# A change to a kernel

A Trainium2 kernel in raw Bass. Each change is traced through the code before it is run; then its result is given, and at the end why.

## The inputs

From the reference program:

~~~python
D_MODEL = 1024
BATCH = 1
SEQ = 512
DEPTH = 2
N_EVEN = (DEPTH + 1) // 2
N_ODD = DEPTH // 2
D_FF = 2816
RMS_EPS = 1e-6
ROPE_THETA = 10000.0
GLA_HEADS = 4
GLA_DK = 64
GLA_DV = 128
GLA_GATE_RANK = 16
GLA_GATE_TAU = 16.0
GLA_CHUNK = 64
POOL_WINDOWS = (2, 4, 8, 16)
POOL_GROUPS = 4
POOL_GROUP_DIM = 128
POOL_DIM = POOL_GROUPS * POOL_GROUP_DIM
ATT_HEADS = 8
ATT_KV_HEADS = 2
ATT_HEAD_DIM = 128
IDX_HEADS = 4
IDX_DIM = 64
TOPK_MAX = 256
Q_BLOCK = 128
EVEN_SIZES = (GLA_HEADS * GLA_DK, GLA_HEADS * GLA_DK, GLA_HEADS * GLA_DV, GLA_HEADS * GLA_DV, GLA_GATE_RANK, POOL_DIM)
EVEN_IN = sum(EVEN_SIZES)
EVEN_SPLITS = tuple(int(s) for s in np.cumsum(EVEN_SIZES)[:-1])
EVEN_MIX = GLA_HEADS * GLA_DV + POOL_DIM
ODD_SIZES = (ATT_HEADS * ATT_HEAD_DIM, ATT_KV_HEADS * ATT_HEAD_DIM, ATT_KV_HEADS * ATT_HEAD_DIM, IDX_HEADS * IDX_DIM, IDX_DIM, IDX_HEADS)
ODD_IN = sum(ODD_SIZES)
ODD_SPLITS = tuple(int(s) for s in np.cumsum(ODD_SIZES)[:-1])
CHUNK = 64
def setup_inputs(seed=0):
    out = dict(first_inputs(seed))
    for name, value in second_inputs(seed + 1).items():
        if name != "x":
            out[name + "_2"] = value
    return out
def setup_inputs(seed=0):
    import zlib
    import numpy as np
    out = dict(_drawn_inputs(seed))
    spreads = {}
    factors = {'ffn1_norm': 3.213,
     'ffn2_norm': 4.175,
     'gla_out_norm': 14.901,
     'pool_scale': 10.645,
     'final_norm': 2.782,
     'ada_b_2': 3.18,
     'a_norm_w_2': 3.113,
     'b_qn_w_2': 8.0,
     'b_kn_w_2': 8.0}
    for name, (base, spread) in spreads.items():
        noise = np.random.default_rng([zlib.crc32(name.encode()), seed]).standard_normal(out[name].shape)
        drawn = base * np.exp(spread * noise) if base else spread * noise
        out[name] = __import__('jax').numpy.asarray(drawn.astype(out[name].dtype))
    for name, factor in factors.items():
        out[name] = (out[name] * factor).astype(out[name].dtype)
    return out
~~~

## The kernel

This version passes the check below. Parts that the changes do not touch are left out, as marked.

~~~python
from contextlib import ExitStack
import concourse.bass as bass
from concourse import mybir
ALU = mybir.AluOpType
ACT = mybir.ActivationFunctionType
AX = mybir.AxisListType
F32 = mybir.dt.float32
F32R = mybir.dt.float32r
I32 = mybir.dt.int32
P = 128
T = 512
D = 1024
KT = D // P
TT = T // P
FF = 2816
# ... lines 16 to 19 left out
ROPE_THETA = 10000.0
# ... lines 21 to 23 left out
GLA_HEADS, GLA_DK, GLA_CHUNK, GLA_TAU = 4, 64, 64, 16.0
GLA_CH = T // GLA_CHUNK
POOL_GROUPS = 4
ATT_HEADS, ATT_KV, ATT_DH = 8, 2, 128
IDX_HEADS, IDX_DIM, TOPK = 4, 64, 128
# ... lines 29 to 32 left out
INV_BLOCK = 16
INV_PART = 64
RAW, SPLIT, BANKS = 4, 4, 4
AHEAD = 3
# ... lines 37 to 55 left out
        first = BASE[f"ffn{f}"][0] + AHEAD
# ... lines 57 to 63 left out
class Steps:
    def __init__(self, sem, names, lead=0):
        self.sem, self.names, self.n, self.lead = sem, list(names), len(names), lead
        self.at = {name: k + 1 + lead for k, name in enumerate(self.names)}
        assert len(self.at) == self.n
        self.next = 0
    def done(self, name):
        assert self.names[self.next % self.n] == name, (name, self.names[self.next % self.n])
        self.next += 1
        return self.sem, 1
    def after(self, name, turn=0):
        return self.sem, turn * self.n + self.at[name]
    def turns_before(self, turn):
        return self.sem, turn * self.n + self.lead
def col(i, n=1, step=T):
    return bass.ds(i * step, n * step)
def first_and_second_block(nc, a, out):
    with ExitStack() as ctx:
        def sem(name):
            return ctx.enter_context(nc.semaphore(name))
# ... lines 84 to 96 left out
        def tile(name, k, n=1, dt=F32):
            assert k + n <= 48
            return nc.alloc_sbuf_tensor_at(name, [P, n * T], dt, offset=arena + k * T * 4)
# ... lines 100 to 103 left out
        sq = [tile(f"sq{k}", 46 + k) for k in range(2)]
# ... lines 105 to 113 left out
        not_above, in_block, off_block = sb("not_above", P), sb("in_block", P), sb("off_block", P)
# ... lines 115 to 134 left out
        bank = [ctx.enter_context(nc.psum_tensor(f"bank{k}", [P, T], F32)) for k in range(8)]
# ... lines 136 to 140 left out
        tile_free = sem("tile_free")
# ... lines 142 to 161 left out
        block = ctx.enter_context(nc.Block())
        pe_, act_, dve_, pool_, sp_ = nc.tensor, nc.scalar, nc.vector, nc.gpsimd, nc.sync
        def load_raw(sp, raw, src, i=0, n=0, cols=(0, P), kts=KT):
            sp.wait_ge(w_lo_done, raw + 1 + i * n)
            dst = w_raw[raw % RAW].rearrange("p (k c) -> p k c", c=P)[:, 0:kts, cols[0]:cols[1]]
            sp.dma_start(dst, src).then_inc(w_loaded[raw % RAW], 16)
        def load(sp, b, src, i=0, n=0, cols=(0, P), kts=KT):
            load_raw(sp, raw_of(b), src, i, n, cols, kts)
        def load_parts(sp, b, before, parts):
            raw = raw_of(b)
            sp.wait_ge(w_lo_done, raw + 1)
            for k, (src, (c0, c1)) in enumerate(parts):
                dst = w_raw[raw % RAW].rearrange("p (k c) -> p k c", c=P)[:, :, c0:c1]
# ... lines 175 to 181 left out
        def split_hi(act, b, i=0, n=0, raws=None):
            raw = raw_of(b)
            act.wait_ge(*loaded(raw, i, n if raws is None else raws))
            act.wait_ge(block_done, b + 1 + i * n)
            act.activation(w_hi[b % SPLIT][:], w_raw[raw % RAW][:], ACT.Copy).then_inc(w_hi_done, 1)
        def split_lo(dve, b, i=0, n=0):
            dve.wait_ge(w_hi_done, b + 1 + i * n)
            s = b % SPLIT
            dve.tensor_tensor(w_lo[s][:], w_raw[raw_of(b) % RAW][:], w_hi[s][:].bitcast(F32), ALU.subtract).then_inc(w_lo_done, 1)
        def products(pe, b, out, rhs_hi, rhs_lo, kts, first, last, i=0, n=0, part=None, parts=2, raws=None, low=None):
# ... lines 192 to 207 left out
        def weight_cols(w, i, k0=0, k1=KT):
# ... lines 209 to 223 left out
        def project_pe(pe, run, b0, t0, count, r=None, begun=0):
# ... lines 225 to 246 left out
        def first_product(pe, run, b0, t0, count=1):
# ... lines 248 to 269 left out
        def down_act(act, b0, kts, after, begun=0):
# ... lines 271 to 287 left out
        def down_dve(dve, b0, t0, kts, scale, after=None, begun=0):
# ... lines 289 to 392 left out
            def after(k):
                fold_hi(act, gain, k, ready, count0)
                square_act(act, r, k, ready, count0)
            return after
        def fold_dve(dve, gain, run, ready, count0):
            def after(k):
                dve.wait_ge(ready, count0 + k)
                dve.wait_ge(x_hi_done, KT * run + k + 1)
                x = slice(k * T, k * T + T)
                dve.scalar_tensor_tensor(x_lo[:, x], hres[:, x], gain[:, k:k + 1], x_hi[:, x].bitcast(F32),
                                         ALU.mult, ALU.subtract).then_inc(x_ready, 1)
# ... lines 404 to 450 left out
        def ffn_sp(sp, f, wi, wo, behind=None):
            b0, _ = BASE[f"ffn{f}"]
            def own(o, i=0, n=0, raws=0):
                src = weight_cols(wi, bass.ds(i * (n // 2 * P) + o // 2 * P + o % 2 * FF, P))
                load_raw(sp, raw_of(b0 + o), src, i, raws)
# ... lines 456 to 517 left out
        def ffn_pe(pe, f, run, r, begun=0):
# ... lines 519 to 564 left out
        def ffn_dve(dve, f, r, after, first=None):
# ... lines 566 to 599 left out
        class Gla:
# ... lines 601 to 613 left out
            e_mid, e_end, e_all, end = ([gla_cols[:, (2 * k + m) * GLA_CH:(2 * k + m + 1) * GLA_CH] for m in range(2)] for k in range(4))
# ... lines 615 to 791 left out
        def gla_act(act, r, after):
# ... lines 793 to 798 left out
            for m in range(2):
                gb = par[:, R_GATEB + m:R_GATEB + m + 1]
# ... lines 801 to 849 left out
            def high(h):
                act.wait_ge(*G.dve.after(f"og{h}" if h < 4 else f"pw{h - 4}"))
                act.activation(h_hi[:, h * T:h * T + T], G.out(h)[:], ACT.Copy).then_inc(*s.done(f"hi{h}"))
# ... lines 853 to 876 left out
        def gla_dve(dve, r, after):
# ... lines 878 to 925 left out
            def masked(h):
                dve.wait_ge(*G.pe.after(f"sc{h}"))
                halves = [P, TT, 2, GLA_CHUNK]
# ... lines 929 to 988 left out
        def gla_pool(pool):
# ... lines 990 to 994 left out
            for g in (3, 2, 1, 0):
                pool.wait_ge(*gla_taken(f"u{g}"))
                src = G.u[g]
                for d in range(g + 1):
                    w, dst = 2 ** d, G.win[d % 2]
# ... lines 1000 to 1002 left out
                    src = dst
# ... lines 1004 to 1016 left out
        class Dsa:
            b0, t0 = BASE["dsa"]
            kk, wi, qi = tile("dsa_kk", 8), tile("dsa_wi", 9), [tile(f"dsa_qi{m}", 10 + m) for m in range(2)]
# ... lines 1020 to 1181 left out
        def dsa_act(act, r, after):
# ... lines 1183 to 1195 left out
            def relus(t):
                for h in range(IDX_HEADS):
                    act.wait_ge(*S.pe.after(f"is{t}{h}"))
                    n = IDX_HEADS * (t - 1) + h
                    if n >= 2:
                        tt, hh = divmod(n - 2, IDX_HEADS)
# ... lines 1202 to 1231 left out
            def high(n):
                t, _, g, _ = dsa_unit(n * DSA_GROUP)
                act.wait_ge(*H.pe.after(f"pv{n * DSA_GROUP + DSA_GROUP - 1}"))
                act.activation(by_heads(h_hi, t, g), heads3(dsa_out(n)), ACT.Copy).then_inc(*H.act.done(f"hi{n}"))
# ... lines 1236 to 1249 left out
        def dsa_dve(dve, r, after):
# ... lines 1251 to 1282 left out
            first, own, upper = bank[S.t0 % BANKS], slice(0, 64), slice(64, P)
# ... lines 1284 to 1356 left out
        def dsa_pool(pool):
# ... lines 1358 to 1389 left out
            for u in H.units:
                x = S.p[u % 4][:, 0:dsa_unit(u)[3]]
# ... lines 1392 to 1397 stand in the diff
            return [f"{n}_{h}" for n in names for h in range(2)]
        class Gdn:
# ... lines 1400 to 1407 stand in the diff
            qT, kT, k_tok, gates = tile("gdn_qT", 16), [tile(f"gdn_kT{h}", (17, 14)[h]) for h in range(2)], tile("gdn_k_tok", 20), tile("gdn_gates", 21)
            zs = [tile(f"gdn_zs{h}", 18 + h) for h in range(2)]
            v_tok, kdec, qdec, attnT, E, Pw, W1, W2, W3, W5 = (
                [tile(f"gdn_{n}{h}", 23 + 10 * h + k) for h in range(2)]
                for k, n in enumerate(("v_tok", "kdec", "qdec", "attnT", "E", "P", "W1_", "W2_", "W3_", "W5_")))
            T = tile("gdn_T", 43, 2)[:, :].rearrange("p (c x) -> p c x", x=P)
            XT, X, F, m, V1, F2, V, CY = Pw[0], Pw[1], W2[0], W2[1], W3[1], W5[0], W5[1], W3[0]
# ... lines 1415 to 1418 left out
            rows_saved, gb_loaded, out_done, halves_begun = (sem(f"gdn_{n}") for n in ("rows_saved", "gb_loaded", "out_done", "halves_begun"))
            prep_pe = Steps(sem("gdn_prep_pe"), ["turn", "last"])
# ... lines 1421 to 1423 left out
        class GdnAt:
# ... lines 1425 to 1432 left out
            def bank(self, n):
                return bank[self.tile[n] % BANKS]
            def free(self, n, i):
                return tile_free, self.tile[n] + 1 + i * 28
            def taken(self, n, i):
                return tile_free, BANKS + self.tile[n] + 1 + i * 28
# ... lines 1439 to 1454 stand in the diff
            pe = Steps(sem("gdn_next_pe"), ["sum_q", "sum_k"])
# ... lines 1456 to 1462 stand in the diff
            dve = Steps(sem("gdn_out_dve"), both(["o", "lo"]))
        class GdnEnd:
            act = Steps(sem("gdn_end_act"), ["ln_0", "rs_0", "ln_1", "rs_1", "hi_0", "hi_1"])
            dve = Steps(sem("gdn_end_dve"), ["on_0", "o_0", "on_1", "o_1", "lo_0", "lo_1"])
        class GdnTurn:
            pe = Steps(sem("gdn_pe"), ["kt", "kk", "qk", "vt_0", "vt_1", "f", "g", "c", "f2", "v", "y", "at"]
# ... lines 1469 to 1478 stand in the diff
            body(0, None, 0, GdnAt("first"))
            with eng.Fori(0, GDN_QK // 2 - 1) as i:
                for m in range(2):
                    body(i * 2 + (1 + m), i * 2 + m, i, GdnAt("mid", m))
            body(GDN_QK - 1, GDN_QK - 2, 0, GdnAt("last"))
        def gdn_odd(at):
            return {"first": 0, "mid": 1 - at.m, "last": 1}[at.kind]
        def first(h):
            return bank[(4, 7)[h]]
        def second(h):
# ... lines 1489 to 1494 stand in the diff
            return x[:, bass.ds(h * TT, TT)].rearrange("p (t c) -> p t c", c=1).to_broadcast([P, TT, P])
        def gdn_sp(sp):
            G, w, wo, b0 = Gdn, a["a_w_in_2"][0], a["a_w_out_2"][0], Gdn.b0
            cols = {"q": (0, P), "k": (GDN_QW, P), "v0": (2 * GDN_QW, 2 * P), "v1": (2 * GDN_QW + P, 2 * P), "z0": (GDN_Z, 2 * P), "z1": (GDN_Z + P, 2 * P)}
# ... lines 1499 to 1504 left out
            def rows_of(j):
                for h in range(2):
                    sp.dma_start(G.gb[h][:], gdn_rows[bass.ds(j * 2 + h, 1), :].to_broadcast([P, T])).then_inc(G.gb_loaded, 16)
# ... lines 1508 to 1536 left out
        def gdn_pe(pe, run):
# ... lines 1538 to 1544 left out
            def halves(step, *ops):
                pe.sem_inc(G.halves_begun, 1)
                for c in range(2 * TT):
                    for out, lhs, rhs in ops:
                        mm = pe.matmul(out[:, c * INV_PART:(c + 1) * INV_PART], lhs(c), rhs(c), start=True, stop=True)
                mm.then_inc(*H.pe.done(step))
            def half_of(x, r):
                return lambda c: x[r, c * INV_PART:(c + 1) * INV_PART]
# ... lines 1553 to 1603 left out
            def turn(j, p, i, at):
# ... lines 1605 to 1612 left out
                pe.wait_ge(*N.pool.after("n_k", j))
# ... lines 1614 to 1617 left out
                if p is not None:
                    pe.wait_ge(*GdnOut.act.after("ln_1", p))
# ... lines 1620 to 1623 left out
                pe.wait_ge(*N.pool.after("n_q", j))
# ... lines 1625 to 1631 left out
                beside("vt")
                beside("inv")
                dve("PT")
                act("vc_1")
                halves("f", (first(0)[a], half_of(G.X, a), of_E(a, a)), (second(0)[b], half_of(G.X, b), of_E(b, b)))
# ... lines 1637 to 1645 stand in the diff
                halves("v", (second(0)[a], half_of(G.F2, a), half_of(G.V1, a)), (second(1)[b], half_of(G.F2, b), half_of(G.V1, b)))
                beside("v")
                dve("vb")
                act("c")
                halves("y", (first(0)[b], half_of(G.CY, a), half_of(G.V, a)), (first(1)[b], half_of(G.V, b), half_of(G.XT, b)))
# ... lines 1651 to 1658 left out
                for t in range(TT):
                    x = slice(t * P, t * P + P)
                    if t:
                        for h in range(2):
                            dve(f"s{t - 1}_{h}")
                            pe.matmul(first(h)[:, 3 * P:4 * P], kT[:, x], G.W1[h][:, 0:P], start=True, stop=True).then_inc(*H.pe.done(f"ks{t}_{h}"))
                        beside(f"ks{t}")
                    for h in range(2):
                        if t:
                            dve(f"r{t}_{h}")
                        pe.matmul(first(h)[:, (t % 2) * P:(t % 2) * P + P], G.T[:, h * TT + t, :], G.W1[h][:, 3 * P:4 * P] if t else G.v_tok[h][:, x],
                                  start=True, stop=True).then_inc(*H.pe.done(f"vn{t}_{h}"))
# ... lines 1671 to 1718 left out
        GDN_CONV = ("q", "k", "v0", "v1")
        def gdn_act(act, after):
            G, N, H, s = Gdn, GdnNext, GdnTurn, Gdn.prep_act
            project_act(act, G.b0, 1)
            act.wait_ge(tile_free, BANKS + G.t0 + 1)
# ... lines 1724 to 1729 left out
            act.preload_act_table_set("natural_log_exp_and_others")
            act.activation(G.ex[r, :], G.ax[r, :], ACT.Exp, scale=-1.0).then_inc(*s.done("ex"))
            act.wait_ge(*s.after("ex"))
# ... lines 1733 to 1739 stand in the diff
            def silu(u, i, at, odd):
                x = gdn_conv(u, odd)
                act.wait_ge(*at.taken(GDN_CONV[u], i))
                act.activation(x[:], x[:], ACT.Silu).then_inc(*N.act.done(f"cs{u}"))
            def squares(j, odd, p=None):
                if p is not None:
                    act.wait_ge(*GdnOut.dve.after("lo_1", p))
                for u in range(2):
                    act.wait_ge(*N.act.after(f"cs{u}", j))
                    act.activation(G.sq[u][:], gdn_conv(u, odd)[:], ACT.Square).then_inc(*N.act.done(f"sq_{'qk'[u]}"))
            def sums(j):
                for u, n in enumerate("qk"):
                    act.wait_ge(*N.pe.after(f"sum_{n}", j))
                    act.activation(G.sq[u][:], second(u)[:], ACT.Copy).then_inc(*N.act.done(f"ss_{n}"))
# ... lines 1754 to 1758 left out
            def roots(j):
                for u, n in enumerate("qk"):
                    act.wait_ge(*N.act.after(f"ln_{n}", j))
                    act.activation(G.sq[u][:], G.sq[u][:], ACT.Exp, scale=-0.5).then_inc(*N.act.done(f"rs_{n}"))
            def gate_rows(j):
                act.wait_ge(G.gb_loaded, j * 32 + 32)
                for h in range(2):
                    act.activation(G.eg_row[h][:], G.gb[h][:], ACT.Exp).then_inc(*N.act.done(f"eg_{h}"))
# ... lines 1767 to 1777 left out
            act.wait_ge(*G.prep_pe.after("last"))
# ... lines 1779 to 1789 left out
            for u in (2, 3):
                silu(u, 0, front, 0)
            logarithms(0)
            roots(0)
            gate_rows(0)
# ... lines 1795 to 1801 stand in the diff
                for h in range(2):
                    act.wait_ge(*O.act.after(f"ln_{h}", p))
                    act.activation(G.W5[h][:], G.W5[h][:], ACT.Exp, scale=-0.5).then_inc(*O.act.done(f"rs_{h}"))
            def gate(h, i, at):
                act.wait_ge(*at.through(f"z{h}", i))
                act.wait_ge(tile_free, BANKS + at.tile[f"z{h}"] + i * 28)
                act.activation(G.zs[h][:], at.bank(f"z{h}")[:], ACT.Silu).then_inc(tile_free, 1)
            def high(p):
                for h in range(2):
                    act.wait_ge(*GdnOut.dve.after(f"o_{h}", p))
                    act.activation(G.o_hi[h][:], G.sq[h][:], ACT.Copy).then_inc(*GdnOut.act.done(f"hi_{h}"))
            def turn(j, p, i, at):
                pe, dve, pool, own = ((lambda n, S=S: act.wait_ge(*S.after(n, j))) for S in (H.pe, H.dve, H.pool, H.act))
                odd, more = 1 - gdn_odd(at), at.kind != "last"
                def run(step, out, src, f, **kw):
                    act.activation(out, src, f, **kw).then_inc(*H.act.done(step))
                def splits(point):
                    for n in GDN_SPLITS[at.kind].get(point, "").split():
                        split(at, i, n)
                def halves(x):
                    return x.rearrange("p (c x) -> p c x", x=INV_PART)
                if p is not None:
                    inverse_roots(p)
                splits("start")
                pe("kt")
                run("kc", G.k_tok[:], second(0)[:], ACT.Copy)
# ... lines 1828 to 1842 stand in the diff
                if more:
                    silu(0, i, at, odd)
                pe("f2")
# ... lines 1846 to 1873 stand in the diff
                    for h in range(2):
                        pe(f"vn{t}_{h}")
                        if t >= 2:
                            pe(f"o{t - 2}_{h}")
# ... lines 1878 to 1887 stand in the diff
                        logarithms(j + 1)
                    if more and t == 2:
# ... lines 1890 to 1894 left out
                for h in range(2):
                    pe(f"o{TT - 1}_{h}")
                    run(f"sq_{h}", G.W3[h][:], second(h)[:], ACT.Square)
                for h in range(2):
# ... lines 1899 to 1905 stand in the diff
            E = GdnEnd
            for h in range(2):
                act.wait_ge(*H.pe.after(f"sum_{h}", GDN_QK - 1))
                act.activation(G.W5[h][:], first(h)[:], ACT.Ln, bias=eps_c, scale=1.0 / P).then_inc(*E.act.done(f"ln_{h}"))
                act.wait_ge(*E.act.after(f"ln_{h}"))
                act.activation(G.W5[h][:], G.W5[h][:], ACT.Exp, scale=-0.5).then_inc(*E.act.done(f"rs_{h}"))
            for h in range(2):
                act.wait_ge(*E.dve.after(f"o_{h}"))
                act.activation(G.o_hi[h][:], G.sq[h][:], ACT.Copy).then_inc(*E.act.done(f"hi_{h}"))
# ... lines 1915 to 1918 left out
        def gdn_dve(dve):
# ... lines 1920 to 1926 left out
            dve.wait_ge(*s.after("g"))
            dve.wait_ge(*G.prep_pool.after("reset"))
# ... lines 1929 to 1935 stand in the diff
                c, src = gdn_conv(u, odd), at.bank(GDN_CONV[u])
                for d, n in ((1, "a"), (2, "b"), (3, None)):
                    if d > 1:
                        dve.wait_ge(*N.dve.after(f"c{'ab'[d - 2]}{u}", j))
                    ins = dve.scalar_tensor_tensor(c[:, d:T], src[:, 0:T - d], par[:, gdn_tap(3 - d, u, j)], c[:, d:T], ALU.mult, ALU.add)
                    if n:
                        ins.then_inc(*N.dve.done(f"c{n}{u}"))
                    else:
                        ins.then_inc(tile_free, 1)
            def out_tile(at, i, p, q):
                dve.wait_ge(*(at.through("Ob", i) if q == KT - 1 else (G.out_done, p * (KT - 1) + (q + 1))))
                if q == 0:
                    dve.wait_ge(tile_free, BANKS + at.tile["O0"] + i * 28)
# ... lines 1949 to 1969 left out
            def gated(p):
                for h in range(2):
                    dve.wait_ge(*H.act.after(f"oc_{h}", p))
                    dve.wait_ge(*GdnOut.pool.after(f"zr_{h}", p))
                    dve.tensor_tensor(G.sq[h][:], G.sq[h][:], G.zs[h][:], ALU.mult).then_inc(*GdnOut.dve.done(f"o_{h}"))
            def low(p):
                for h in range(2):
                    dve.wait_ge(*GdnOut.act.after(f"hi_{h}", p))
                    dve.tensor_tensor(G.o_lo[h][:], G.sq[h][:], G.o_hi[h][:].bitcast(F32), ALU.subtract).then_inc(*GdnOut.dve.done(f"lo_{h}"))
            def turn(j, p, i, at):
                pe, act, pool, own = ((lambda n, S=S: dve.wait_ge(*S.after(n, j))) for S in (H.pe, H.act, H.pool, H.dve))
                odd, more = 1 - gdn_odd(at), at.kind != "last"
                def done(step):
                    return H.dve.done(step)
                def tt(step, out, x, y, op):
                    dve.tensor_tensor(out, x, y, op).then_inc(*done(step))
                def splits(point):
                    for n in GDN_SPLITS[at.kind].get(point, "").split():
                        split(at, i, n)
                def outs(*qs):
                    if p is not None:
                        for q in qs:
                            out_tile(at, i, p, q)
# ... lines 1993 to 2013 stand in the diff
                    n = GDN_STEPS - k
                    if k:
                        own(f"tb{k - 1}")
# ... lines 2017 to 2024 left out
                tt("P", G.XT[:, :].rearrange("p (c b i) -> p c b i", c=2 * TT, i=INV_BLOCK), G.inv.rearrange("p c (b i) -> p c b i", b=1).to_broadcast(full),
                   own_block[:, :].rearrange("p (c b i) -> p c b i", c=1, i=1).to_broadcast(full), ALU.mult)
                own("P")
                dve.transpose(G.X[:], G.XT[:]).then_inc(*done("PT"))
                def halves(x):
# ... lines 2030 to 2060 stand in the diff
                pe("at")
                dve.tensor_copy(G.T[a, :, a], halves(first(0)[a])).then_inc(*done("at"))
# ... lines 2063 to 2072 stand in the diff
                            pe(f"ks{t}_{h}")
# ... lines 2074 to 2079 stand in the diff
                        outs(*((2,), (3,), (5,), (7,))[t])
                    for h in range(2):
                        if t == TT - 1:
# ... lines 2083 to 2090 left out
                    if more:
                        outs(*((), (), (1,), (3, 4))[t])
                    else:
                        outs(*((), (4,), (6,), ())[t])
# ... lines 2095 to 2101 stand in the diff
            last = GdnAt("last")
            E = GdnEnd
            for h in range(2):
                dve.wait_ge(*E.act.after(f"rs_{h}"))
                dve.wait_ge(*H.act.after(f"oc_{h}", p))
                dve.tensor_tensor(G.sq[h][:], G.sq[h][:], G.W5[h][:], ALU.mult).then_inc(*E.dve.done(f"on_{h}"))
                dve.wait_ge(*E.dve.after(f"on_{h}"))
                dve.wait_ge(*last.taken(f"z{h}", 0))
                dve.tensor_tensor(G.sq[h][:], G.sq[h][:], G.zs[h][:], ALU.mult).then_inc(*E.dve.done(f"o_{h}"))
            for h in range(2):
                dve.wait_ge(*E.act.after(f"hi_{h}"))
                dve.tensor_tensor(G.o_lo[h][:], G.sq[h][:], G.o_hi[h][:].bitcast(F32), ALU.subtract).then_inc(*E.dve.done(f"lo_{h}"))
# ... lines 2114 to 2117 left out
        def gdn_pool(pool):
# ... lines 2119 to 2123 left out
            pool.memset(t3(G.reset)[:, :, 0:1], 0.0).then_inc(*s.done("reset"))
            pool.wait_ge(*s.after("reset"))
            pool.memset(G.T[P // 2:P, :, 0:P // 2], 0.0).then_inc(*s.done("zero"))
            def front(j, odd):
                pool.wait_ge(G.gb_loaded, j * 32 + 32)
                for h in range(2):
                    pool.tensor_tensor(t3(G.dec[h]), t3(G.gb[h]), by_row(not_above), ALU.add).then_inc(*N.pool.done(f"da_{h}"))
                for h in range(2):
                    pool.wait_ge(*N.pool.after(f"da_{h}", j))
                    pool.tensor_tensor(t3(G.dec[h]), t3(G.dec[h]), by_col(G.g, j * 2 + h), ALU.subtract).then_inc(*N.pool.done(f"db_{h}"))
                for u, n in ((1, "k"), (0, "q")):
                    x = gdn_conv(u, odd)
                    pool.wait_ge(*N.act.after(f"rs_{n}", j))
                    pool.tensor_tensor(x[:], x[:], G.sq[u][:], ALU.mult).then_inc(*N.pool.done(f"n_{n}"))
# ... lines 2138 to 2147 stand in the diff
                act, dve = ((lambda n, S=S: pool.wait_ge(*S.after(n, j))) for S in (H.act, H.dve))
                def tt(step, out, x, y, op):
                    pool.tensor_tensor(out, x, y, op).then_inc(*H.pool.done(step))
                if p is not None:
# ... lines 2152 to 2157 left out
                pool.wait_ge(*N.pool.after("n_q", j))
# ... lines 2159 to 2164 left out
                if p is not None:
                    for h in range(2):
                        pool.wait_ge(*GdnOut.act.after(f"rs_{h}", p))
                        pool.tensor_tensor(G.zs[h][:], G.zs[h][:], G.W5[h][:], ALU.mult).then_inc(*GdnOut.pool.done(f"zr_{h}"))
# ... lines 2169 to 2172 left out
        class Fox:
# ... lines 2174 to 2176 left out
            q2, q3, k2, k3 = ([tile(f"fox_{n}_{h}", 8 + 2 * k + h, dt=F32R) for h in range(2)] for k, n in enumerate(("q2", "q3", "k2", "k3")))
            q, k, v = (tile(f"fox_{n}", 16 + t) for t, n in enumerate(("q", "k", "v")))
            z, v_tok = [tile(f"fox_z{m}", 19 + m) for m in range(2)], [tile(f"fox_v_tok{m}", (21, 30)[m]) for m in range(2)]
            sq, sd = ([tile(f"fox_{n}{k}", t + k) for k in range(2)] for n, t in (("sq", 31), ("sd", 33)))
            p_all, pT = [tile(f"fox_p{h}", 36 + 3 * h, 3) for h in range(2)], [tile(f"fox_pT{k}", 42 + k) for k in range(2)]
            gated = tile("fox_gated", 46)
# ... lines 2183 to 2512 left out
        def rows(src):
            src = src.flatten()
            return src.rearrange("(r c) -> r c", c=P)
        def start_rows(sp):
            sp.wait_ge(rows_zeroed, 1)
            for name, r in ROWS[1:]:
                src = rows(a[name])
# ... lines 2520 to 2536 left out
        def start_act(act):
            act.preload_act_table_set("natural_log_exp_and_others")
            name, r = ROWS[0]
            src = rows(a[name])
# ... lines 2541 to 2555 left out
        def start_pool(pool):
            made = [0]
# ... lines 2558 to 2681 left out
            def after(k):
                if k == KT - 1:
                    act.activation(small[:, 72 + r % 8:73 + r % 8], eps_c, ACT.Sqrt)
                act.wait_ge(tile_free, resid("fox") + k)
                x = slice(k * T, k * T + T)
                act.activation(y_T[:, x], hres[:, x], ACT.Copy, scale=gain[:, k:k + 1]).then_inc(out_normed, 1)
                square_act(act, r, k, tile_free, resid("fox"))
# ... lines 2689 to 2807 left out
def kernel(**inputs):
# ... lines 2809 to 2814 left out
    for name in _INS:
        v = _np.ascontiguousarray(inputs[name])
        arrays[f"in_{name}_dram"] = v
        args[name] = nc.dram_tensor(f"in_{name}_dram", v.shape, _mybir.dt.from_np(v.dtype), kind="ExternalInput").ap()
    inv = _np.concatenate([_np.float32(ROPE_THETA) ** (-_np.arange(0, d, 2, dtype=_np.float32) / _np.float32(d))
                           for d in (ATT_DH, IDX_DIM, IDX_DIM)]).astype(_np.float32)[None, :]
    arrays["in_inv_dram"] = inv
    args["inv"] = nc.dram_tensor("in_inv_dram", inv.shape, _mybir.dt.float32, kind="ExternalInput").ap()
# ... lines 2823 to 2826 left out
~~~

## The check

Each version is built for the chip and then run in the instruction-level simulator with its race detector on. The run must end, and the outputs must be finite and agree with the reference within bounds. A version can fail by a data race, a semaphore race, a deadlock, NaN or inf, wrong values, a read of memory that it has not written, or a refusal by the build. The simulator fills memory that was never written with NaN and refuses most reads of bytes that still belong to an earlier tile.

## Change 1, to the kernel above

~~~diff
--- before.py
+++ after.py
@@ -1392,6 +1392,7 @@
                 pool.wait_ge(*H.dve.after(f"ri{u}"))
                 pool.tensor_tensor(x, x, S.rinv[:, u:u + 1].to_broadcast([P, dsa_unit(u)[3]]), ALU.mult).then_inc(*H.pool.done(f"pn{u}"))
         gdn_cols, gdn_blocks = tile("gdn_cols", 22), tile("gdn_blocks", 21)
+        gdn_dn_both = tile("gdn_dn_both", 12, 2)
         gdn_dec1 = nc.alloc_sbuf_tensor_at("gdn_dec1", [P, T], F32, offset=ada_sum_at)
         gdn_rows = nc.dram_tensor("gdn_rows", (GDN_HEADS, T), F32, kind="Internal").ap()
         def both(names):
@@ -1400,8 +1401,8 @@
             b0, t0 = BASE["gdn"]
             o_hi, o_lo = ([tile(f"gdn_o_{n}{h}", k + h, dt=F32R) for h in range(2)] for n, k in (("hi", 0), ("lo", 2)))
             gb, dec, eg_row = [sumsq, rstd], [ada_hi, gdn_dec1], [tile(f"gdn_eg_row{h}", 8 + h) for h in range(2)]
-            sq, dn_off = ([tile(f"gdn_{n}{h}", k + h) for h in range(2)] for n, k in (("sq", 10), ("dn_off", 12)))
-            dn_in = [tile(f"gdn_dn_in{h}", (15, 47)[h]) for h in range(2)]
+            sq = [tile(f"gdn_sq{h}", 10 + h) for h in range(2)]
+            dn_both, dn_off, dn_in = gdn_dn_both, [gdn_dn_both[:, 0:T], gdn_dn_both[:, T:2 * T]], tile("gdn_dn_in", 15)
             blocks = gdn_blocks
             across, rows = gdn_blocks[:, 3 * P:4 * P], tile("gdn_rows_of_blocks", 4, 4)
             C, inv, tmp = (gdn_blocks[:, k * P:k * P + P].rearrange("p (c i) -> p c i", i=INV_BLOCK) for k in range(3))
@@ -1439,16 +1440,16 @@
             def through(self, n, i):
                 return block_done, SPLIT + self.block[n] + 1 + i * 16
         GDN_BESIDE = {
-            "first": {"kt": "k0", "kk": "k1", "vt": "k2 k3", "inv": "v00 v01 v02 v03 v10 v11 v12", "c": "v13", "v": "z00", "y": "z01",
-                      "at": "z02", "vn0": "z03", "ks1": "z10", "vn1": "z11", "ks2": "z12", "vn3": "z13"},
-            "mid": {"kt": "q0", "kk": "q1", "vt": "q2 q3", "inv": "k0 k1 k2 k3 v00 v01 v02 v03 v10", "c": "v11", "f2": "v12", "v": "v13 z00", "y": "z01",
-                    "at": "z02", "vn0": "z03", "ds0": "z10", "ks1": "z11", "vn1": "z12", "ds1": "z13", "ks2": "O0", "vn2": "O1", "ds2": "O2",
+            "first": {"kt": "k0", "kk": "k1", "vt": "k2 k3", "inv": "v00 v01 v02 v03 v10 v11 v12", "c": "v13", "y": "z00",
+                      "at": "z01 z02", "vn0": "z03", "ks1": "z10", "vn1": "z11", "ks2": "z12", "vn3": "z13"},
+            "mid": {"kt": "q0", "kk": "q1", "vt": "q2 q3", "inv": "k0 k1 k2 k3 v00 v01 v02", "c": "v03", "f2": "v10", "v": "v11 v12", "y": "v13 z00",
+                    "at": "z01 z02", "vn0": "z03", "ds0": "z10", "ks1": "z11", "vn1": "z12", "ds1": "z13", "ks2": "O0", "vn2": "O1", "ds2": "O2",
                     "ks3": "O3", "vn3": "O4", "o3": "O5 O6 O7"},
             "last": {"kt": "z00", "kk": "z01", "vt": "z02 z03", "inv": "z10 z11 z12 z13", "v": "O0", "y": "O1", "at": "O2", "vn0": "O3", "ks1": "O4",
                      "vn1": "O5", "ks2": "O6", "vn2": "O7"}}
-        GDN_SPLITS = {"first": {"start": "q", "vc": "k", "f": "v0", "f2": "v1", "at": "z0", "end": "z1"},
-                      "mid": {"start": "q", "vc": "k", "f": "v0", "f2": "v1", "at": "z0", "vn1": "z1", "vn3": "Oa", "end": "Ob"},
-                      "last": {"start": "z0", "f": "z1", "f2": "Oa", "vn3": "Ob"}}
+        GDN_SPLITS = {"first": {"start": "q", "vc": "k", "f": "v0", "vn0": "v1", "r1": "z0"},
+                      "mid": {"start": "-", "PT": "q", "vc": "k", "f": "v0", "vn0": "v1", "r1": "z0", "vn2": "z1", "vn3": "Oa"},
+                      "last": {"start": "- z0", "f": "z1", "vn0": "Oa", "vn3": "Ob"}}
         GDN_STEPS = INV_BLOCK - 1
         GDN_EARLY = ("q", "k", "v0")
         class GdnNext:
@@ -1456,7 +1457,7 @@
             act = Steps(sem("gdn_next_act"), ["cw0", "cw1", "cs0", "cw2", "cs1", "sq_q", "sq_k", "cw3", "ss_q", "ss_k", "cs2", "cs3",
                                               "ln_q", "ln_k", "rs_q", "rs_k", "eg_0", "eg_1", "dec_0", "dec_1"])
             dve = Steps(sem("gdn_next_dve"), [f"c{n}{u}" for u in range(4) for n in "ab"])
-            pool = Steps(sem("gdn_next_pool"), both(["da", "db"]) + ["n_k", "n_q"] + both(["dn", "in", "off"]))
+            pool = Steps(sem("gdn_next_pool"), both(["da", "db"]) + ["n_k", "n_q"] + both(["dn"]) + ["in"] + both(["off"]))
         class GdnOut:
             act = Steps(sem("gdn_out_act"), both(["ln", "rs", "hi"]))
             pool = Steps(sem("gdn_out_pool"), both(["zr"]))
@@ -1469,10 +1470,10 @@
                        + [n for t in range(TT) for n in (both([f"ks{t}"]) if t else []) + both([f"vn{t}"])
                           + [f"{n}{t}_{h}" for h in range(2) for n in (["o", "ds"] if t < TT - 1 else ["o"])]]
                        + both(["sum"]))
-            act = Steps(sem("gdn_act"), ["kc", "vc_0", "vc_1", "fa", "fb", "c", "f2a", "y", "bt", "ct"]
+            act = Steps(sem("gdn_act"), ["kc", "vc_0", "vc_1", "fa", "fb", "ga", "gb", "c", "f2a", "y", "bt", "ct"]
                         + [n for t in range(TT) for n in both([f"vn{t}"])] + both(["sq", "oc"]))
-            dve = Steps(sem("gdn_dve"), both(["m", "in"]) + ["across", "rows"] + both(["E"]) + [f"{n}{k}" for k in range(GDN_STEPS) for n in ("ta", "tb")]
-                        + ["P", "PT"] + both(["at"]) + ["ga", "gb", "ha", "hb", "f2b", "va", "vb", "at"]
+            dve = Steps(sem("gdn_dve"), ["m", "in", "across", "rows"] + both(["E"]) + [f"{n}{k}" for k in range(GDN_STEPS) for n in ("ta", "tb")]
+                        + ["P", "PT"] + ["ha", "hb", "f2b"] + both(["at"]) + ["va", "vb", "at"]
                         + [n for t in range(TT) for n in (both([f"r{t}"]) if t else []) + (both([f"s{t}"]) if t < TT - 1 else [])])
             pool = Steps(sem("gdn_pool"), ["eye"] + both(["qd"]) + both(["kd"]))
         def gdn_turns(eng, body):
@@ -1489,6 +1490,12 @@
             return bank[(5, 6)[h]]
         def t3(x):
             return x[:, :].rearrange("p (t c) -> p t c", c=P)
+        def gdn_squares():
+            return [slice(32 * q, 32 * q + 32) for q in range(4)]
+        def squares_of(x):
+            return x[:, 0:2 * TT * 32].rearrange("p (c i) -> p c i", i=32)
+        def in_square(x, r):
+            return x[r, :].rearrange("p (c i) -> p c i", i=P)[:, :, r]
         def by_row(x):
             return x[:, :].rearrange("p (t c) -> p t c", t=1).to_broadcast([P, TT, P])
         def by_col(x, h):
@@ -1637,9 +1644,9 @@
                 halves("g", (second(0)[a], of_E(a, a), half_of(G.X, a)), (second(1)[b], of_E(b, b), half_of(G.X, b)))
                 halves("c", (first(0)[b], half_of(G.X, a), of_E(a, b)))
                 beside("c")
-                act("fb")
-                dve("gb")
-                halves("f2", (first(0)[a], half_of(G.m, a), half_of(G.F, a)), (first(1)[b], half_of(G.m, b), half_of(G.F, b)))
+                act("gb")
+                dve("hb")
+                halves("f2", (first(0)[a], half_of(G.m, a), half_of(G.F, a)), (second(1)[b], half_of(G.m, b), half_of(G.F, b)))
                 beside("f2")
                 act("f2a")
                 dve("f2b")
@@ -1733,7 +1740,7 @@
             act.activation(G.ax[r, :], G.ex[r, :], ACT.Ln, bias=1.0).then_inc(*s.done("ln"))
             act.activation(neg_a[r, :], neg_a[r, :], ACT.Exp).then_inc(*s.done("ea"))
             def split(at, i, n):
-                split_hi(act, at.block[n] + AHEAD, i, 16)
+                split_hi(act, at.b - 1 + AHEAD if n == "-" else at.block[n] + AHEAD, i, 16)
             def conv(u, j, i, at, odd):
                 act.wait_ge(*at.through(GDN_CONV[u], i))
                 act.activation(gdn_conv(u, odd)[:], at.bank(GDN_CONV[u])[:], ACT.Copy, scale=par[:, gdn_tap(3, u, j)]).then_inc(*N.act.done(f"cw{u}"))
@@ -1795,7 +1802,6 @@
             decays(0)
             def inverse_roots(p):
                 O = GdnOut
-                act.preload_act_table_set("natural_log_exp_and_others")
                 for h in range(2):
                     act.wait_ge(*H.pe.after(f"sum_{h}", p))
                     act.activation(G.W5[h][:], first(h)[:], ACT.Ln, bias=eps_c, scale=1.0 / P).then_inc(*O.act.done(f"ln_{h}"))
@@ -1828,15 +1834,19 @@
                 for h in range(2):
                     pe(f"vt_{h}")
                     run(f"vc_{h}", G.v_tok[h][:], second(1 - h)[:], ACT.Copy)
-                splits("vc")
+                splits("PT")
                 if more:
                     pool("qd_1")
                     conv(0, j + 1, i, at, odd)
+                    splits("vc")
                     conv(1, j + 1, i, at, odd)
                 a, b = slice(0, P // 2), slice(P // 2, P)
                 pe("f")
                 run("fa", G.F[a, :], first(0)[a], ACT.Copy)
                 run("fb", G.F[b, :], second(0)[b], ACT.Copy)
+                pe("g")
+                run("ga", G.m[a, :], second(0)[a], ACT.Copy)
+                run("gb", G.m[b, :], second(1)[b], ACT.Copy)
                 pe("c")
                 run("c", G.CY[a, :], first(0)[b], ACT.Copy)
                 splits("f")
@@ -1846,28 +1856,24 @@
                 if p is not None:
                     act.wait_ge(*GdnOut.pool.after("zr_0", p))
                 run("f2a", G.F2[a, :], first(0)[a], ACT.Copy)
+                if p is not None:
+                    high(p)
                 if more:
                     conv(2, j + 1, i, at, odd)
-                if p is not None:
-                    high(p)
-                splits("f2")
                 pe("y")
                 run("y", G.CY[b, :], first(0)[b], ACT.Copy)
                 run("bt", G.T[b, :, b], halves(first(1)[b]), ACT.Copy)
                 if more:
                     silu(1, i, at, odd)
                     squares(j + 1, odd, p)
-                    conv(3, j + 1, i, at, odd)
                 else:
                     for h in range(2):
                         gate(h, i, at)
                 pe("at")
                 run("ct", G.T[a, :, b], halves(first(1)[a]), ACT.Copy)
                 if more:
+                    conv(3, j + 1, i, at, odd)
                     sums(j + 1)
-                splits("at")
-                if more:
-                    silu(2, i, at, odd)
                 for t in range(TT):
                     if not more and t == TT - 1:
                         act.preload_act_table_set("natural_log_exp_and_others")
@@ -1878,10 +1884,12 @@
                             pe(f"ds{t - 2}_{h}")
                         run(f"vn{t}_{h}", G.W1[h][:, (1 + t % 2) * P:(2 + t % 2) * P], first(h)[:, (t % 2) * P:(t % 2) * P + P], ACT.Copy,
                             scale=G.beta[:, bass.ds((j * 2 + h) * TT + t, 1)])
-                    splits(f"vn{t}")
                     if more and t == 0:
+                        silu(2, i, at, odd)
                         silu(3, i, at, odd)
                         gate(0, i, at)
+                    splits(f"vn{t}")
+                    splits(f"r{t}")
                     if at.kind == "mid" and t == 1:
                         gate(1, i, at)
                     if more and t == 1:
@@ -1899,7 +1907,8 @@
                     if more:
                         act.wait_ge(*N.pool.after("n_q", j + 1))
                     run(f"oc_{h}", G.sq[h][:], second(h)[:], ACT.Copy, scale=par[:, R_GDNN:R_GDNN + 1])
-                splits("end")
+                if more:
+                    act.preload_act_table_set("natural_log_exp_and_others")
             act.wait_ge(*G.prep_dve.after("negb"))
             gdn_turns(act, turn)
             end = GdnAt("end")
@@ -1929,7 +1938,7 @@
             dve.tensor_tensor_scan(G.gates[r, :], G.reset[r, :], G.x[r, :], 0.0, ALU.mult, ALU.add).then_inc(*s.done("cum"))
             dve.tensor_copy(G.last_row[:, 0:P], ident[:, P - 1:P].to_broadcast([P, P])).then_inc(*s.done("last_row"))
             def split(at, i, n):
-                split_lo(dve, at.block[n] + AHEAD, i, 16)
+                split_lo(dve, at.b - 1 + AHEAD if n == "-" else at.block[n] + AHEAD, i, 16)
             def conv(u, j, i, at, odd):
                 dve.wait_ge(*at.through(GDN_CONV[u], i))
                 dve.wait_ge(*N.act.after(f"cw{u}", j))
@@ -1993,21 +2002,23 @@
                 splits("start")
                 def of_block(x, h):
                     return x[:, TT * h:TT * h + TT, :].rearrange("p t (b i) -> p t b i", b=1)
-                for h in range(2):
-                    dve.wait_ge(*N.pool.after(f"off_{h}", j))
-                    pe("kk")
-                    tt(f"m_{h}", G.W1[h][:], first(0)[:], G.dn_in[h][:], ALU.mult)
-                for h in range(2):
-                    own(f"m_{h}")
-                    dve.tensor_reduce(G.C[:, TT * h:TT * h + TT, :], G.W1[h][:, :].rearrange("p (t b i) -> p t i b", t=TT, i=INV_BLOCK), AX.X,
-                                      ALU.add).then_inc(*done(f"in_{h}"))
+                dve.wait_ge(*N.pool.after("in", j))
+                pe("kk")
+                for r in gdn_squares():
+                    made = dve.tensor_tensor(squares_of(G.W1[0])[r].rearrange("p (h t) i -> p h t i", h=2),
+                                             first(0)[r, :].rearrange("p (h t i) -> p h t i", h=1, i=P)[:, :, :, r].to_broadcast([32, 2, TT, 32]),
+                                             squares_of(G.dn_in)[r].rearrange("p (h t) i -> p h t i", h=2), ALU.mult)
+                made.then_inc(*done("m"))
+                own("m")
+                tt("in", G.C[:, :, :], squares_of(G.W1[0])[:, :, 0:INV_BLOCK], squares_of(G.W1[0])[:, :, INV_BLOCK:2 * INV_BLOCK], ALU.add)
                 by_row_of_block = [P, 4 * GDN_STEPS, 2, INV_BLOCK]
-                own("in_1")
+                own("in")
                 dve.transpose(G.across.rearrange("p (b k g) -> p g b k", b=2, g=4), gdn_blocks[:, 0:P]).then_inc(*done("across"))
                 own("across")
                 dve.transpose(G.rows[:, 0:P * GDN_STEPS],
                               G.across.rearrange("p (b x r) -> p x b r", b=2, r=1)[:, 0:4 * GDN_STEPS].to_broadcast(by_row_of_block)).then_inc(*done("rows"))
                 for h in range(2):
+                    dve.wait_ge(*N.pool.after(f"off_{h}", j))
                     tt(f"E_{h}", G.E[h][:], first(0)[:], G.dn_off[h][:], ALU.mult)
                 for k in range(GDN_STEPS):
                     rows = G.rows[:, k * P:k * P + P].rearrange("p (c i) -> p c i", i=INV_BLOCK)
@@ -2030,31 +2041,30 @@
                     return x.rearrange("p (c x) -> p c x", x=INV_PART)
                 def eye(r):
                     return ident[r, r].rearrange("p (c x) -> p c x", c=1).to_broadcast([P // 2, 2 * TT, INV_PART])
+                splits("PT")
+                if more:
+                    dve.wait_ge(tile_free, BANKS + at.tile["q"] + i * 28)
+                    conv(0, j + 1, i, at, odd)
+                pe("g")
+                for n, r, src in (("ha", a, second(0)), ("hb", b, second(1))):
+                    tt(n, halves(G.V1[r, :]), halves(src[r]), eye(r), ALU.add)
+                if p is not None:
+                    gated(p)
+                pe("f2")
+                if p is not None:
+                    dve.wait_ge(*GdnOut.pool.after("zr_0", p))
+                dve.tensor_copy(G.F2[b, :], second(1)[b]).then_inc(*done("f2b"))
                 for h in range(2):
                     pe("qk")
                     dve.wait_ge(*N.act.after(f"dec_{h}", j))
                     tt(f"at_{h}", G.attnT[h][:], first(1)[:], G.dec[h][:], ALU.mult)
-                if more:
-                    dve.wait_ge(tile_free, BANKS + at.tile["q"] + i * 28)
-                    conv(0, j + 1, i, at, odd)
-                pe("g")
-                for n, r, src in (("ga", a, second(0)), ("gb", b, second(1))):
-                    dve.tensor_copy(G.m[r, :], src[r]).then_inc(*done(n))
-                for n, r, src in (("ha", a, second(0)), ("hb", b, second(1))):
-                    tt(n, halves(G.V1[r, :]), halves(src[r]), eye(r), ALU.add)
-                pe("f2")
-                if p is not None:
-                    dve.wait_ge(*GdnOut.pool.after("zr_0", p))
-                dve.tensor_copy(G.F2[b, :], first(1)[b]).then_inc(*done("f2b"))
-                if p is not None:
-                    gated(p)
-                splits("vc")
                 pe("v")
                 own("hb")
                 for n, r, src in (("va", a, second(0)), ("vb", b, second(1))):
                     tt(n, G.V[r, :], G.V1[r, :], src[r], ALU.add)
                 if p is not None:
                     low(p)
+                splits("vc")
                 if more:
                     conv(1, j + 1, i, at, odd)
                 splits("f")
@@ -2063,10 +2073,8 @@
                 if more:
                     conv(2, j + 1, i, at, odd)
                     conv(3, j + 1, i, at, odd)
-                splits("f2")
                 if not more and p is not None:
                     outs(0, 1)
-                splits("at")
                 for t in range(TT):
                     if t:
                         for h in range(2):
@@ -2074,6 +2082,7 @@
                             x = slice(t * P, t * P + P)
                             dve.scalar_tensor_tensor(G.W1[h][:, 3 * P:4 * P], first(h)[:, 3 * P:4 * P], G.neg_eg[:, bass.ds((j * 2 + h) * TT + t, 1)],
                                                      G.v_tok[h][:, x], ALU.mult, ALU.add).then_inc(*done(f"r{t}_{h}"))
+                    splits(f"r{t}")
                     if more:
                         outs(*((), (), (0,), (2,))[t])
                     else:
@@ -2095,7 +2104,6 @@
                     splits(f"vn{t}")
                 if more:
                     outs(5, 6, 7)
-                splits("end")
             gdn_turns(dve, turn)
             p = GDN_QK - 1
             end = GdnAt("end")
@@ -2138,10 +2146,14 @@
                 for h in range(2):
                     pool.wait_ge(*N.act.after(f"dec_{h}", j))
                     pool.tensor_tensor(t3(G.dn_off[h]), t3(G.dec[h]), by_col(G.negb, j * 2 + h), ALU.mult).then_inc(*N.pool.done(f"dn_{h}"))
-                for n, dst, mask in (("in", G.dn_in, in_block), ("off", G.dn_off, off_block)):
-                    for h in range(2):
-                        pool.wait_ge(*N.pool.after(f"dn_{h}" if n == "in" else f"in_{h}", j))
-                        pool.tensor_tensor(t3(dst[h]), t3(G.dn_off[h]), by_row(mask), ALU.mult).then_inc(*N.pool.done(f"{n}_{h}"))
+                pool.wait_ge(*N.pool.after("dn_1", j))
+                for r in gdn_squares():
+                    made = pool.tensor_tensor(squares_of(G.dn_in)[r], in_square(G.dn_both, r), in_block[r, r].rearrange("p (c i) -> p c i", c=1).to_broadcast([32, 2 * TT, 32]),
+                                              ALU.mult)
+                made.then_inc(*N.pool.done("in"))
+                pool.wait_ge(*N.pool.after("in", j))
+                for h in range(2):
+                    pool.tensor_tensor(t3(G.dn_off[h]), t3(G.dn_off[h]), by_row(off_block), ALU.mult).then_inc(*N.pool.done(f"off_{h}"))
             pool.wait_ge(*G.prep_dve.after("negb"))
             front(0, 0)
             def turn(j, p, i, at):
~~~

### Trace

1. The hunks in order.
 - `gdn_dn_both` is a two-slot tile at 12. `dn_off` becomes two slices of it, and `dn_in` becomes one tile at 15.
 - `GDN_BESIDE` and `GDN_SPLITS` move products and weight splits, adding a "-" split.
 - The `Steps` lists change: pool has one `in`, act gains `ga gb`, dve has single `m` and `in` and moves `at_h`.
 - New 32-square views are added.
 - PE `f2` waits on act `gb` and dve `hb`, and its second output becomes `second(1)[b]`.
 - ACT gets the `ga`/`gb` copies. Convolutions, silus, splits and a table preload move.
 - DVE computes compact `m`/`in`, runs `conv(0)` and `gated` earlier, and runs `at_h` after `f2b`.
 - Pool builds compact `dn_in`, then `off` in place.

2. Is the class-body `T` in `gdn_dn_both[:, 0:T]` the later `T = tile("gdn_T"...)`? The class name is unbound at that line, so lookup reaches the module value 512. The slices are 0:512 and 512:1024, the old slots 12 and 13.

3. Do the `Steps` orders match? DVE issues m, in, across, rows, E_0, E_1, ta/tb, P, PT, ha, hb, f2b, at_0, at_1, va, vb, at, as listed. ACT issues fa, fb, ga, gb, c, f2a, y, bt, ct, as listed. The next-head ACT order is cw0, cw1, cs0, cw2, cs1, sq, sq, cw3, ss, ss, cs2, cs3, also as listed. Pool's dn_0, dn_1, in, off_0, off_1 agrees. No builder assertion follows.

4. Is compact `in` equal to the old reduction? For q=1, rows 32:64 take columns 32:64 of each of 8 blocks, giving [32,8,32], masked by `in_block[32:64,32:64]`. The old code summed eight groups of 16, only the diagonal one nonzero. The new code adds the two groups of 16 inside the square, one of them zero. The last q=3 uses 96:128 likewise. All 256 columns of `dn_in` are written on all four quadrants before `in`, and `m` writes the same 256 columns of `W1[0]` before `own("m")`. Nothing here is read unwritten.

5. Are the operands legal? Pool reads SBUF only. DVE `m` has one PSUM and one SBUF input, at most three free dimensions, and starts at 0, 32, 64 and 96. Only the last of four instructions increments. By the Trainium skill's DVE page that queue is in order. Each pool core likewise goes through its instructions in sequence, and completion needs all cores. `off` overwrites `dn_off` only after `in`, and each `E_h` waits `off_h`. This closes.

6. Can split order deadlock? Take first blocks q..z1 as 0..5 and the first mid as q=6, k=7, v0=8, v1=9. In the first turn the splits make 3, 4, 5, 6 and 7. The first mid's "-" is 6-1+3=8, and `PT` makes 9. PE reaches block 8 at `inv` and block 9 (`v10`) at `f2`. The split of 8 needs block 4 finished, and the split of 9 needs block 5; both finished in the preceding turn.
 A middle turn then makes z0, z1, Oa, Ob and the next turn's first two blocks at vc, f, vn0, r1, vn2 and vn3, on both engines in that order. The last turn's "- z0" makes its own Oa and Ob before `v` and `vn1` need them. ACT's `vc` sits under `more`, and the last turn has no such entry. No cycle appears.

7. Do tile banks hold? In mid, z0 reuses q's bank, released by DVE `conv(0)`, now before `g`. `conv(1)` comes after `vb`, ahead of z10 at `ds0`. ACT `conv(3)` follows `ct`, and its block completes beside `y`. DVE `conv(3)` waits `cw3`. `silu(2)` comes after both. The waits advance.

8. Do moved output steps clobber anything? `gated(p)` waits `zr_0` and `zr_1`, which covers `W5[1]` before `va` writes `V`. ACT `f2a` waits `zr_0` explicitly. `high` waits `o_h`, and `squares` waits `lo_1`. The gate writes of `zs` follow those waits.

9. Does f2's new output overwrite live data? `second(1)[b]` is read by ACT `gb` and DVE `hb`, and PE waits both. The next write, `v`, waits `f2b`. `first(1)` holds qk until `at_1`; its next write, `y`, waits `vb`, later than `at_1`. No PE write overlaps these reads.

10. What orders the two readers of g? PE writes `second(0)[a]` and `second(1)[b]`, with one increment of `g`. ACT does `pe("g")`, then
 `run("ga", G.m[a, :], second(0)[a], ACT.Copy)` and `run("gb", G.m[b, :], second(1)[b], ACT.Copy)`.
 DVE does `pe("g")`, then the `ha`/`hb` loop reading `second(0)[a]` and `second(1)[b]`. `second(0)` is bank 5, rows 0:64; `second(1)` is bank 6, rows 64:128. Thus `ga` and `ha` read bank 5 in quadrants 0 and 1, and `gb` and `hb` read bank 6 in quadrants 2 and 3.
 DVE has no wait on act `ga` or `gb`, and ACT has none on `ha` or `hb`. Before the change all four ran on DVE.

11. Could an earlier wait separate them by accident? ACT comes from `fb`, possibly after `conv(1)`. DVE comes from `conv(0)`, which waits only `cw0`. Both can be parked on `g` and start together. In the last turn neither has a convolution and both simply wait for `g`. PE's joint wait before `f2` comes after both reads and orders neither against the other. The Trainium skill's PSUM page says ScalarE and VectorE may not be in the same bank and quadrant at once, reads against reads included, and that the chip raises `PSUM_COLLISION`. It prescribes a semaphore guard by bank × quadrant, and none exists for this pair.

12. Other fresh pairs are ordered or apart. ACT `c` reads `first(0)[b]` while PE `f2` writes `first(0)[a]`, in different quadrants. ACT `f2a` is in bank 4 and DVE `f2b` in bank 6. The `conv` pairs are chained by `cw`.

13. The split cycle, compact mask, moved waits and new f2 bank all close. The remaining fault is the unordered `ga`/`ha` and `gb`/`hb` access to banks 5 and 6, met in the first turn. Values would stay correct in an ordinary model, since both only read, so the outcome depends on the check counting a two-engine read as a bank conflict. The forecast is a PSUM bank conflict reported at these reads.

Verdict before the run: it fails with a data race (chance of passing: 46 in 100).

### Result

The version failed with a data race.

~~~text
PsumBankConflict: PSUM bank conflict (core 0): Activation READ(bank5) and the earlier DVE READ(bank5) both use PSUM bank 5, partitions 0-31, and nothing orders them: the earlier instruction is DVE instruction #1337 and engine Activation is only synchronized with DVE instructions through #1333.
Prior Instruction I-8098 : DVE TensorTensor wait:S[gdn_pe]>=7 out=[dt.float32@gdn_W3_1_225_set:[[512, 64], [1, 512]]] in=[dt.float32@bank5_set:[[512, 64], [1, 512]], dt.float32@ident_86_set:[[128, 64], [0, 8], [1, 64]]] op=AluOpType.add  update:S[gdn_dve]++1
Current Instruction I-4517 : ACT Activation wait:S[gdn_pe]>=7 out=[dt.float32@gdn_W2_1_223_set:[[512, 64], [1, 512]]] in=[dt.float32@bank5_set:[[512, 64], [1, 512]], 0, 1, 0] func=ActivationFunctionType.Copy  update:S[gdn_act]++1
~~~

## Trying a fix

Step 10 found this fault: Activation I-4517 is `ga`, I-8098 is DVE's `ha`, both released by `gdn_pe` at 7, both in bank 5. `gb`/`hb` repeat it in bank 6. An ACT wait on `hb` supplies both orders and opens no cycle, since DVE reaches `hb` without `ga` or `gb`.

~~~diff
--- before.py
+++ after.py
@@ -1846,4 +1846,5 @@
                 run("fb", G.F[b, :], second(0)[b], ACT.Copy)
                 pe("g")
+                dve("hb")
                 run("ga", G.m[a, :], second(0)[a], ACT.Copy)
                 run("gb", G.m[b, :], second(1)[b], ACT.Copy)
~~~

Waiting for `hb` puts both ACT reads after both DVE reads, so banks 5 and 6 are covered. Before `hb`, DVE needs from ACT only the `PT` split and `cw0` in the printed lines, both issued earlier by ACT, so no cycle appears. No step count or memory total changes. The run stopped in the first turn, so a later conflict in the moved convolutions or splits could still be hidden; a pass is likelier than not. Chance of passing: 74 in 100.

The patched version passed the check.

The pass confirms that nothing else in the build or the simulated run failed; the patched version was not run on a chip. The patch cures the fault, with slightly more order than needed: `ga` in bank 5 also waits for `hb` in bank 6. "only the `PT` split and `cw0`" is false: in every turn `splits("start")` needs ACT's halves too, and Pool's `in` and `off` depend on ACT's `dec`. ACT issues the `start` splits before the new wait, and `dec` belongs to the preparation made before the turn, so the finding of no cycle stands.

## Why change 1 failed

The deciding rule is in the Trainium skill's PSUM page: two engines on one bank and quadrant need an order, reads against reads included. Before change 1 the copies and the adds all ran in DVE's one queue, which kept them apart. That page measures `PSUM_COLLISION` and mostly wrong data for colliding readers on trn2, so a chip is exposed whenever the reads overlap.

The trace in hindsight. The forecast was right, and by the real cause. Step 10 decided it, with step 11 showing that nothing orders the pair and step 12 clearing the neighbours.

Step 11 is false in "`conv(0)`, which waits only `cw0`": DVE `conv` also waits `at.through(...)` and its own `ca0` and `cb0`, and the caller waits `tile_free` first. None of these orders DVE against `ga`, so the finding stands. Step 7's "`silu(2)` comes after both" goes too far: `silu(2)` follows ACT's `conv(3)` in its queue, but it waits only for its own tile to be taken, so nothing printed puts it after DVE's `conv(3)`. Step 6 puts the last turn's need for `Ob` at `vn1`, but PE's `out_tile` uses both `Oa` and `Ob` for every output tile, so `Ob` is needed from `O0`, which `GDN_BESIDE` places at `v`. The splits at the start of that turn precede either point.

The failing run settles the doubt left in step 13, whether the check counts two reads as a bank conflict: it does. Step 7 rested on tile numbers that are left out, and step 6 partly on the left-out `BASE` and block tables; the patched version keeps those lines, and no fault is reported there.

To carry over. When a change moves a PSUM access from one engine to another, list every other access to that bank and quadrant, reads and writes alike, and find an order, by one wait or a chain of waits, between each pair on different engines, since a shared wait on the producer does not order two readers against each other.
